# The scalar engine's loop over the latent-attention heads, and the waits the tensor engine makes before scoring a head

A Trainium2 kernel in raw Bass, reviewed for correctness before it was run.

## The reference

~~~python
import math
import jax, jax.numpy as jnp
from jax import lax
import numpy as np
D_MODEL = 1024
BATCH = 1
SEQ = 512
DEPTH = 1
CONV_CH = D_MODEL // 2
CONV_WIDTH = 31
MLA_HEADS = 8
QK_NOPE = D_MODEL // 16
QK_ROPE = D_MODEL // 32
V_DIM = D_MODEL // 16
Q_LORA = 3 * D_MODEL // 8
KV_LORA = D_MODEL // 4
N_BRANCH = 2
IN_COLS = 2 * CONV_CH + Q_LORA + KV_LORA + QK_ROPE + N_BRANCH * D_MODEL
MEM_LEN = 256
X_HEADS = 4
X_HEAD_DIM = D_MODEL // 8
D_FF = 4 * D_MODEL
Q_BLOCK = 128
ROPE_THETA = 10000.0
EPS = 1e-6
def rms_norm(x, g):
    xf = x.astype(jnp.float32)
    y = xf * lax.rsqrt(jnp.mean(xf * xf, axis=-1, keepdims=True) + EPS)
    return (y * g.astype(jnp.float32)).astype(x.dtype)
def layer_norm(x, g, b):
    xf = x.astype(jnp.float32)
    mu = jnp.mean(xf, axis=-1, keepdims=True)
    var = jnp.mean(jnp.square(xf - mu), axis=-1, keepdims=True)
    y = (xf - mu) * lax.rsqrt(var + EPS)
    return (y * g.astype(jnp.float32) + b.astype(jnp.float32)).astype(x.dtype)
def rope_tables(positions):
    half = QK_ROPE // 2
    inv_freq = ROPE_THETA ** (-jnp.arange(half, dtype=jnp.float32) / half)
    ang = positions.astype(jnp.float32)[..., None] * inv_freq
    return jnp.cos(ang), jnp.sin(ang)
def apply_rope(t, cos, sin):
    half = t.shape[-1] // 2
    t1, t2 = t[..., :half], t[..., half:]
    c, s = cos.astype(t.dtype), sin.astype(t.dtype)
    return jnp.concatenate([t1 * c - t2 * s, t2 * c + t1 * s], axis=-1)
def conformer_conv(conv_in, conv_w, conv_b, ln_g, ln_b, w_conv_out):
    a, gt = jnp.split(conv_in, 2, axis=-1)
    z = a * jax.nn.sigmoid(gt)
    rhs = conv_w.astype(z.dtype).reshape(CONV_WIDTH, 1, CONV_CH)
    z = lax.conv_general_dilated(
        z, rhs, window_strides=(1,), padding=[(CONV_WIDTH - 1, 0)],
        dimension_numbers=("NWC", "WIO", "NWC"), feature_group_count=CONV_CH)
    z = z + conv_b
    z = layer_norm(z, ln_g, ln_b)
    z = jax.nn.silu(z)
    return z @ w_conv_out
def mla_attention(c_q, c_kv, k_rope_raw, cos, sin, q_norm_g, w_uq, kv_norm_g, w_ukv, w_mla_out):
    B, S, _ = c_q.shape
    q = rms_norm(c_q, q_norm_g) @ w_uq
    q = q.reshape(B, S, MLA_HEADS, QK_NOPE + QK_ROPE)
    q_nope, q_rope = q[..., :QK_NOPE], q[..., QK_NOPE:]
    q_rope = apply_rope(q_rope, cos[:, :, None, :], sin[:, :, None, :])
    kv = rms_norm(c_kv, kv_norm_g) @ w_ukv
    kv = kv.reshape(B, S, MLA_HEADS, QK_NOPE + V_DIM)
    k_nope, v = kv[..., :QK_NOPE], kv[..., QK_NOPE:]
    k_rope = apply_rope(k_rope_raw, cos, sin)
    scale = (QK_NOPE + QK_ROPE) ** -0.5
    n_blk = S // Q_BLOCK
    qn = (q_nope * scale).reshape(B, n_blk, Q_BLOCK, MLA_HEADS, QK_NOPE).transpose(1, 0, 2, 3, 4)
    qr = (q_rope * scale).reshape(B, n_blk, Q_BLOCK, MLA_HEADS, QK_ROPE).transpose(1, 0, 2, 3, 4)
    key_idx = jnp.arange(S)
    neg = jnp.finfo(jnp.float32).min
    def attend(args):
        qn_b, qr_b, blk = args
        s = jnp.einsum("bqhd,bkhd->bhqk", qn_b, k_nope, preferred_element_type=jnp.float32)
        s = s + jnp.einsum("bqhr,bkr->bhqk", qr_b, k_rope, preferred_element_type=jnp.float32)
        q_idx = blk * Q_BLOCK + jnp.arange(Q_BLOCK)
        mask = key_idx[None, :] <= q_idx[:, None]
        s = jnp.where(mask[None, None], s, neg)
        p = jax.nn.softmax(s, axis=-1).astype(v.dtype)
        return jnp.einsum("bhqk,bkhd->bqhd", p, v)
    o = lax.map(attend, (qn, qr, jnp.arange(n_blk)))
    o = o.transpose(1, 0, 2, 3, 4).reshape(B, S, MLA_HEADS * V_DIM)
    return o @ w_mla_out
def memory_cross_attention(u, mem_n, w_xq, w_xkv, w_xo):
    B, S, _ = u.shape
    q = (u @ w_xq).reshape(B, S, X_HEADS, X_HEAD_DIM) * (X_HEAD_DIM ** -0.5)
    kv = (mem_n @ w_xkv).reshape(B, MEM_LEN, 2, X_HEADS, X_HEAD_DIM)
    k, v = kv[:, :, 0], kv[:, :, 1]
    s = jnp.einsum("bqhd,bkhd->bhqk", q, k, preferred_element_type=jnp.float32)
    p = jax.nn.softmax(s, axis=-1).astype(v.dtype)
    o = jnp.einsum("bhqk,bkhd->bqhd", p, v).reshape(B, S, X_HEADS * X_HEAD_DIM)
    return o @ w_xo
def first_inputs(seed: int = 0) -> dict:
    key = jax.random.key(seed)
    ks = jax.random.split(key, 32)
    f32 = jnp.float32
    def w(k, shape, fan_in):
        return jax.random.normal(k, shape, f32) * (fan_in ** -0.5)
    def gain(k, shape):
        return 1.0 + 0.02 * jax.random.normal(k, shape, f32)
    L = DEPTH
    x = jax.random.normal(ks[0], (BATCH, SEQ, D_MODEL), f32)
    mem = jax.random.normal(ks[1], (BATCH, MEM_LEN, D_MODEL), f32)
    offsets = jax.random.randint(ks[2], (BATCH, 1), 0, 4096, dtype=jnp.int32)
    positions = offsets + jnp.arange(SEQ, dtype=jnp.int32)[None, :]
    return {
        "x": x,
        "mem": mem,
        "positions": positions,
        "norm_mix_g": gain(ks[3], (L, D_MODEL)),
        "w_in": w(ks[4], (L, D_MODEL, IN_COLS), D_MODEL),
        "conv_w": w(ks[5], (L, CONV_WIDTH, CONV_CH), CONV_WIDTH),
        "conv_b": 0.02 * jax.random.normal(ks[6], (L, CONV_CH), f32),
        "conv_ln_g": gain(ks[7], (L, CONV_CH)),
        "conv_ln_b": 0.02 * jax.random.normal(ks[8], (L, CONV_CH), f32),
        "w_conv_out": w(ks[9], (L, CONV_CH, D_MODEL), CONV_CH),
        "q_norm_g": gain(ks[10], (L, Q_LORA)),
        "w_uq": w(ks[11], (L, Q_LORA, MLA_HEADS * (QK_NOPE + QK_ROPE)), Q_LORA),
        "kv_norm_g": gain(ks[12], (L, KV_LORA)),
        "w_ukv": w(ks[13], (L, KV_LORA, MLA_HEADS * (QK_NOPE + V_DIM)), KV_LORA),
        "w_mla_out": w(ks[14], (L, MLA_HEADS * V_DIM, D_MODEL), MLA_HEADS * V_DIM),
        "w_out": w(ks[15], (L, D_MODEL, D_MODEL), D_MODEL),
        "norm_xattn_g": gain(ks[16], (L, D_MODEL)),
        "norm_mem_g": gain(ks[17], (L, D_MODEL)),
        "w_xq": w(ks[18], (L, D_MODEL, X_HEADS * X_HEAD_DIM), D_MODEL),
        "w_xkv": w(ks[19], (L, D_MODEL, 2 * X_HEADS * X_HEAD_DIM), D_MODEL),
        "w_xo": w(ks[20], (L, X_HEADS * X_HEAD_DIM, D_MODEL), X_HEADS * X_HEAD_DIM),
        "norm_mlp_g": gain(ks[21], (L, D_MODEL)),
        "w_mlp1": w(ks[22], (L, D_MODEL, D_FF), D_MODEL),
        "w_mlp2": w(ks[23], (L, D_FF, D_MODEL), D_FF),
        "final_norm_g": gain(ks[24], (D_MODEL,)),
    }
def first_block(x, mem, positions, norm_mix_g, w_in, conv_w, conv_b, conv_ln_g, conv_ln_b,
              w_conv_out, q_norm_g, w_uq, kv_norm_g, w_ukv, w_mla_out, w_out,
              norm_xattn_g, norm_mem_g, w_xq, w_xkv, w_xo, norm_mlp_g, w_mlp1, w_mlp2,
              final_norm_g):
    cos, sin = rope_tables(positions)
    B, S, _ = x.shape
    cut = np.cumsum([2 * CONV_CH, Q_LORA, KV_LORA, QK_ROPE]).tolist()
    h = x
    for l in range(DEPTH):
        u = rms_norm(h, norm_mix_g[l])
        proj = u @ w_in[l]
        conv_in, c_q, c_kv, k_rope_raw, gate_logits = jnp.split(proj, cut, axis=-1)
        conv_out = conformer_conv(conv_in, conv_w[l], conv_b[l], conv_ln_g[l], conv_ln_b[l],
                                  w_conv_out[l])
        mla_out = mla_attention(c_q, c_kv, k_rope_raw, cos, sin, q_norm_g[l], w_uq[l],
                                kv_norm_g[l], w_ukv[l], w_mla_out[l])
        gates = jax.nn.sigmoid(gate_logits).reshape(B, S, N_BRANCH, D_MODEL)
        merged = gates[:, :, 0] * conv_out + gates[:, :, 1] * mla_out
        h = h + merged @ w_out[l]
        u = rms_norm(h, norm_xattn_g[l])
        mem_n = rms_norm(mem, norm_mem_g[l])
        h = h + memory_cross_attention(u, mem_n, w_xq[l], w_xkv[l], w_xo[l])
        u = rms_norm(h, norm_mlp_g[l])
        h = h + jnp.square(jax.nn.relu(u @ w_mlp1[l])) @ w_mlp2[l]
    return rms_norm(h, final_norm_g)
CHUNK = 128
A_WIDTH = D_MODEL
A_GROUPS = 8
A_GROUP_DIM = A_WIDTH // A_GROUPS
N_HEADS = 16
HEAD_DIM = 64
B_WIDTH = N_HEADS * HEAD_DIM
DILATED_PATTERNS = ((128, 1), (512, 4), (2048, 16))
BLOCK = 128
N_BRANCHES = 2
NEG_INF = -1e30
IN_COLS_2 = 3 * A_WIDTH + 4 * B_WIDTH + N_BRANCHES * D_MODEL
def rmsnorm(x, g):
    xf = x.astype(jnp.float32)
    y = xf * lax.rsqrt(jnp.mean(xf * xf, axis=-1, keepdims=True) + EPS)
    return (y * g.astype(jnp.float32)).astype(x.dtype)
def chunked_spatial_gating(u, v, w_s, b_s, g_v):
    Bn, S, _ = v.shape
    v = rmsnorm(v, g_v)
    vc = v.reshape(Bn, S // CHUNK, CHUNK, A_GROUPS, A_GROUP_DIM)
    causal = jnp.tril(jnp.ones((CHUNK, CHUNK), dtype=bool))
    w = jnp.where(causal[None], w_s, 0).astype(v.dtype)
    mixed = jnp.einsum('gts,bcsgd->bctgd', w, vc) + b_s.T[None, None, :, :, None]
    return u * mixed.reshape(Bn, S, A_WIDTH)
def dilated_pattern(q, k, v, slopes, window, dilation):
    Bn, H, S, Dh = q.shape
    L = S // dilation
    nback = window // dilation
    nb = -(-L // BLOCK)
    pad = nb * BLOCK - L
    def to_blocks(t):
        t = t.reshape(Bn, H, L, dilation, Dh).transpose(0, 1, 3, 2, 4)
        t = jnp.pad(t, ((0, 0), (0, 0), (0, 0), (0, pad), (0, 0)))
        return t.reshape(Bn, H, dilation, nb, BLOCK, Dh)
    qb, kb, vb = to_blocks(q), to_blocks(k), to_blocks(v)
    def with_prev(t):
        prev = jnp.pad(t, ((0, 0), (0, 0), (0, 0), (1, 0), (0, 0), (0, 0)))[:, :, :, :-1]
        return jnp.concatenate([prev, t], axis=4)
    kw, vw = with_prev(kb), with_prev(vb)
    qpos = jnp.arange(BLOCK)[:, None] + BLOCK
    kpos = jnp.arange(2 * BLOCK)[None, :]
    dist = qpos - kpos
    key_idx = (jnp.arange(nb)[:, None, None] - 1) * BLOCK + kpos[None]
    valid = (dist >= 0) & (dist <= nback) & (key_idx >= 0)
    s = jnp.einsum('bhrnqd,bhrnkd->bhrnqk', qb, kw) * (Dh ** -0.5)
    s = s - slopes[None, :, None, None, None, None] * (dist * dilation).astype(jnp.float32)
    s = jnp.where(valid[None, None, None], s, NEG_INF)
    m = jnp.max(s, axis=-1)
    p = jnp.exp(s - m[..., None])
    l = jnp.sum(p, axis=-1)
    o = jnp.einsum('bhrnqk,bhrnkd->bhrnqd', p, vw) / l[..., None]
    def from_blocks(t):
        t = t.reshape(Bn, H, dilation, nb * BLOCK, *t.shape[5:])[:, :, :, :L]
        t = jnp.moveaxis(t, 2, 3)
        return t.reshape(Bn, H, S, *t.shape[4:])
    return from_blocks(o), from_blocks(m), from_blocks(l)
def dilated_attention(q, k, v):
    Bn, S, _ = q.shape
    heads = lambda t: t.astype(jnp.float32).reshape(Bn, S, N_HEADS, HEAD_DIM).transpose(0, 2, 1, 3)
    qh, kh, vh = heads(q), heads(k), heads(v)
    slopes = 2.0 ** (-8.0 * jnp.arange(1, N_HEADS + 1, dtype=jnp.float32) / N_HEADS)
    outs = [dilated_pattern(qh, kh, vh, slopes, w, d) for (w, d) in DILATED_PATTERNS]
    m_all = jnp.max(jnp.stack([m for (_, m, _) in outs]), axis=0)
    alphas = [l * jnp.exp(m - m_all) for (_, m, l) in outs]
    num = sum(a[..., None] * o for a, (o, _, _) in zip(alphas, outs))
    o = num / sum(alphas)[..., None]
    return o.transpose(0, 2, 1, 3).reshape(Bn, S, B_WIDTH).astype(q.dtype)
def second_inputs(seed: int = 0) -> dict:
    key = jax.random.key(seed)
    ks = jax.random.split(key, 10)
    f32 = jnp.float32
    x = jax.random.normal(ks[0], (BATCH, SEQ, D_MODEL), f32)
    g_norm = 1.0 + 0.05 * jax.random.normal(ks[1], (DEPTH, D_MODEL), f32)
    w_in = jax.random.normal(ks[2], (DEPTH, D_MODEL, IN_COLS_2), f32) * D_MODEL ** -0.5
    w_s = jax.random.normal(ks[3], (DEPTH, A_GROUPS, CHUNK, CHUNK), f32) * CHUNK ** -0.5
    b_s = 1.0 + 0.1 * jax.random.normal(ks[4], (DEPTH, A_GROUPS, CHUNK), f32)
    g_v = 1.0 + 0.05 * jax.random.normal(ks[5], (DEPTH, A_WIDTH), f32)
    w_proj_a = jax.random.normal(ks[6], (DEPTH, A_WIDTH, D_MODEL), f32) * A_WIDTH ** -0.5
    w_proj_b = jax.random.normal(ks[7], (DEPTH, B_WIDTH, D_MODEL), f32) * B_WIDTH ** -0.5
    w_out = jax.random.normal(ks[8], (DEPTH, D_MODEL, D_MODEL), f32) * D_MODEL ** -0.5
    g_final = 1.0 + 0.05 * jax.random.normal(ks[9], (D_MODEL,), f32)
    return {"x": x, "g_norm": g_norm, "w_in": w_in, "w_s": w_s, "b_s": b_s, "g_v": g_v,
            "w_proj_a": w_proj_a, "w_proj_b": w_proj_b, "w_out": w_out, "g_final": g_final}
def second_block(x, g_norm, w_in, w_s, b_s, g_v, w_proj_a, w_proj_b, w_out, g_final):
    splits = [A_WIDTH, 2 * A_WIDTH, 3 * A_WIDTH,
              3 * A_WIDTH + B_WIDTH, 3 * A_WIDTH + 2 * B_WIDTH,
              3 * A_WIDTH + 3 * B_WIDTH, 3 * A_WIDTH + 4 * B_WIDTH]
    for layer in range(DEPTH):
        h = rmsnorm(x, g_norm[layer])
        proj = h @ w_in[layer]
        a_u, a_v, a_gate, q, k, v, b_gate, gate_logits = jnp.split(proj, splits, axis=-1)
        y_a = chunked_spatial_gating(jax.nn.gelu(a_u), jax.nn.gelu(a_v),
                                     w_s[layer], b_s[layer], g_v[layer]) * jax.nn.silu(a_gate)
        y_b = dilated_attention(q, k, v) * jax.nn.silu(b_gate)
        g_a, g_b = jnp.split(jax.nn.sigmoid(gate_logits), N_BRANCHES, axis=-1)
        merged = g_a * (y_a @ w_proj_a[layer]) + g_b * (y_b @ w_proj_b[layer])
        x = x + merged @ w_out[layer]
    return rmsnorm(x, g_final)
def setup_inputs(seed=0):
    out = dict(first_inputs(seed))
    for name, value in second_inputs(seed + 1).items():
        if name != "x":
            out[name + "_2"] = value
    return out
def reference(
    x, mem, positions, norm_mix_g, w_in, conv_w, conv_b, conv_ln_g, conv_ln_b, w_conv_out,
    q_norm_g, w_uq, kv_norm_g, w_ukv, w_mla_out, w_out, norm_xattn_g, norm_mem_g, w_xq, w_xkv,
    w_xo, norm_mlp_g, w_mlp1, w_mlp2, final_norm_g, g_norm_2, w_in_2, w_s_2, b_s_2, g_v_2,
    w_proj_a_2, w_proj_b_2, w_out_2, g_final_2,
):
    x = first_block(
        x, mem, positions, norm_mix_g, w_in, conv_w, conv_b, conv_ln_g, conv_ln_b, w_conv_out,
        q_norm_g, w_uq, kv_norm_g, w_ukv, w_mla_out, w_out, norm_xattn_g, norm_mem_g, w_xq,
        w_xkv, w_xo, norm_mlp_g, w_mlp1, w_mlp2, final_norm_g,
    )
    return second_block(
        x, g_norm_2, w_in_2, w_s_2, b_s_2, g_v_2, w_proj_a_2, w_proj_b_2, w_out_2, g_final_2,
    )
_drawn_inputs = setup_inputs
def setup_inputs(seed=0):
    import zlib
    import numpy as np
    out = dict(_drawn_inputs(seed))
    spreads = {}
    factors = {'norm_mix_g': 6.6,
     'conv_b': 3.83,
     'conv_ln_g': 6.507,
     'conv_ln_b': 7.825,
     'q_norm_g': 8.0,
     'kv_norm_g': 8.0,
     'norm_xattn_g': 8.0,
     'norm_mem_g': 8.0,
     'norm_mlp_g': 8.065,
     'final_norm_g': 2.682,
     'b_s_2': 8.232,
     'g_v_2': 25.124}
    for name, (base, spread) in spreads.items():
        noise = np.random.default_rng([zlib.crc32(name.encode()), seed]).standard_normal(out[name].shape)
        drawn = base * np.exp(spread * noise) if base else spread * noise
        out[name] = __import__('jax').numpy.asarray(drawn.astype(out[name].dtype))
    for name, factor in factors.items():
        out[name] = (out[name] * factor).astype(out[name].dtype)
    return out
~~~

## The kernel before

This version deadlocked:

~~~text
DeadlockException: Deadlock detected!
simulate(): machine quiescent with 19 timeline(s) still parked — deadlock:
  core 0 I-1012: parked on SemWait { wait: SyncWait { sync_type: semaphore, id: 145, ant_name: Some("tap_done"), wait_mode: sem_ge_imm, wait_value: Some(128), wait_reg: None }, receive_overhead_ns: 8 }
  core 0 I-1870: parked on DeviceAcquire { device: Engine { engine: PE, component: WAIT_STAGE }, role: OTHER, parts: DeviceParts { mask: 65535, mode: 0 } }
  core 0 I-1870: parked on SemWait { wait: SyncWait { sync_type: semaphore, id: 150, ant_name: Some("probs_scaled"), wait_mode: sem_ge_reg, wait_value: None, wait_reg: Some("PE_tmp_1830") }, receive_overhead_ns: 29 }
  core 0 I-1872: parked on DeviceAcquire { device: Engine { engine: PE, component: WAIT_STAGE }, role: OTHER, parts: DeviceParts { mask: 65535, mode: 0 } }
  core 0 I-228: parked on SemWait { wait: SyncWait { sync_type: semaphore, id: 119, ant_name: Some("lo_made"), wait_mode: sem_ge_imm, wait_value: Some(47), wait_reg: None }, receive_overhead_ns: 0 }
  core 0 I-5448: parked on SemWait { wait: SyncWait { sync_type: semaphore, id: 116, ant_name: Some("swapped_landed"), wait_mode: sem_ge_reg, wait_value: None, wait_reg: Some("Activation_tmp_5445") }, receive_overhead_ns: 4 }
  core 0 I-7507: parked on SemWait { wait: SyncWait { sync_type: semaphore, id: 118, ant_name: Some("hi_made"), wait_mode: sem_ge_imm, wait_value: Some(47), wait_reg: None }, receive_overhead_ns: 7 }
[cut]
~~~

Parts that the change does not touch are left out, as marked.

~~~python
from contextlib import ExitStack
import numpy as np
import concourse.bass as bass
from concourse import mybir
F32 = mybir.dt.float32
F32R = mybir.dt.float32r
I32 = mybir.dt.int32
ALU = mybir.AluOpType
ACT = mybir.ActivationFunctionType
AX_X = mybir.AxisListType.X
P = 128
S = 512
D = 1024
DT = D // P
QT = S // P
MEM = 256
CONV = 512
CT = CONV // P
TAPS = 31
PAD = TAPS - 1
HEADS = 8
NOPE, ROPE, VD = 64, 32, 64
QLORA, KVLORA = 384, 256
XH, XD = 4, 128
FF = 4096
EPS = 1e-6
BIG = 1e30
PAIRS = 8
GELU_A = 0.044715
GELU_C = 0.7978845608028654
LINEAR_Q_SCALE = -float((NOPE + ROPE) ** -0.5)
CROSS_Q_SCALE = -float(XD ** -0.5)
DILATED_Q_SCALE = -0.125
VECS = [("norm_mix_g", 8), ("conv_b", 4), ("conv_ln_g", 4), ("conv_ln_b", 4), ("q_norm_g", 3), ("kv_norm_g", 2),
        ("norm_xattn_g", 8), ("norm_mem_g", 8), ("norm_mlp_g", 8), ("final_norm_g", 8), ("g_norm_2", 8),
        ("g_v_2", 8), ("g_final_2", 8)]
COL, NVEC = {}, 0
# ... lines 38 to 40 left out
PHASES = [("latent", 6, 6), ("conv", 8, 8), ("heads", 32, 32), ("mla_out", 4, 8), ("conv_out", 4, 8),
# ... lines 42 to 48 left out
NORMS = [("mix", 0), ("q", 3), ("kv", 2), ("conv", 4), ("mem", 8), ("xattn", 8), ("mlp", 8), ("second", 0),
         ("final", 0), ("gate_v", 0), ("out", 8)]
ADDED = ["q", "kv", "conv", "mem", "xattn", "mlp", "out"]
NORM_NO = {n: k for k, (n, _) in enumerate(NORMS)}
BROADCAST = ["q", "kv", "conv", "mem", "mlp", "second", "final"]
BC_NO = {n: k for k, n in enumerate(BROADCAST)}
# ... lines 55 to 62 left out
SPLITS = [("mix", 8, 0), ("q", 3, 1), ("kv", 2, 1), ("xattn", 8, 0), ("mlp", 8, 0), ("raw", 8, 0),
# ... lines 64 to 68 left out
NORMED_IN = ((0,), (1,), (2,), (3,), (4,), (5, 6), (7,), ())
COUNTS = {n: (c, j) for n, c, j in PHASES}
NCONST = 4 + 16
SEL_MADE = 7
ROUND = 1.5 * 2.0 ** 23
TWO_PI = (6.28125, 0.00193500518798828125, 2 * np.pi - 6.28125 - 0.00193500518798828125)
TWO_PI = tuple(float(v) for v in TWO_PI)
def chunk_size(c):
    k = c - CHUNK0["heads"]
    return 1024 if not 0 <= k < COUNTS["heads"][0] else (3 * P, 2 * P, 1024, 1024)[k % 4]
class Idx:
    def __init__(self, static, per=0, i=None):
        self.static, self.per, self.i = static, per, i
    def __add__(self, k):
        return Idx(self.static + k, self.per, self.i)
    def times(self, m, k=0):
        v = self.static * m + k
# ... lines 86 to 94 left out
def build(nc, a, out):
    ctx = ExitStack()
    with ctx:
        def sem(name):
            return ctx.enter_context(nc.semaphore(name))
        def sb(name, shape, dt=F32, stack=ctx):
            return stack.enter_context(nc.sbuf_tensor(name, shape, dt))
        def bank(name):
            return ctx.enter_context(nc.psum_tensor(name, [P, 512], F32))
# ... lines 104 to 121 left out
        st.enter_context(nc.sbuf_tensor("low_half", [P, 16 * S], F32))
# ... lines 123 to 125 left out
        s2.close()
        gates = sb("gates", [P, 16, S], stack=st)
        st.close()
        st = ExitStack()
# ... lines 130 to 201 left out
        atok = sb("atok", [P, QT, P])
        cq = gates[:, 11:16, :]
        acc, z = conv[:, 0:CT, 0:S], conv[:, 1:CT + 1, :]
        ws, bsb = ya[:, PAIRS - 1, 0:P], ya[:, PAIRS - 1, P:2 * P]
# ... lines 206 to 210 left out
        TOTAL = {"q": pt[:, 0:S], "kv": vtok[:].rearrange("p q d -> p (q d)")}
# ... lines 212 to 269 left out
        def wait(eng, s, v):
            if not isinstance(v, int) or v > 0:
                eng.wait_ge(s, v)
        def now(eng, v):
            return v if isinstance(v, int) else eng.snap(eng.to_reg(v))
        def phase(name, per_c=0, per_j=0, i=None):
            return Idx(CHUNK0[name], per_c, i), Idx(JOB0[name], per_j, i)
        def col(name, k=0):
            return cols[:, COL[name] + k:COL[name] + k + 1]
# ... lines 279 to 287 left out
        BC_READ = {n: (u_made, NORMED0[n] + k) for n, k in (("q", 3), ("kv", 2))}
        BC_READ.update(conv=(y_norm, CT), mem=(mem_scaled, 1), mlp=(mlp_scaled, 1), second=(rbc_made, 1),
                       final=(x1_made, DT))
        NTOK = {"mem": MEM}
        WIDTH = {"q": QLORA, "kv": KVLORA, "conv": CONV}
        NTILES = dict(NORMS)
        SPLIT_TILES = {n: k for n, k, _ in SPLITS}
        SLOTS = {"mlp": (qt, kt)}
        KEYS = [P * (q + 1) for q in range(QT)]
        LOFF = [0, 128, 384, 768]
        SBANK = [(0, 0), (0, 128), (1, 0), (2, 0)]
        SCORES_AT = [1, 1, 2, 3]
        FIRST, SECOND = [tr[0], tr[0], tr[1], ob], [sc[0], sc[0], sc[1], sc[2]]
        TURNED = ([(tr[0], 0), (tr[1], 0), (ob, 0), (tr[1], 384)], [(sc[0], 0), (sc[1], 0), (sc[2], 0), (sc[2], 256)])
        WEIGHTS = ([qt[:, 0:512], kt[:, 0:384], pts[:, 0:256], kt[:, 384:512]],
                   [pt[:, 0:512], pt[:, 512:896], pts[:, 256:512], pts[:, 512:640]])
        FIRST_WEIGHTS = ([pa[:, 0:512], pa[:, 512:896], pa[:, 896:1152], pa[:, 1152:1280]],
# ... lines 305 to 307 left out
        def _(sp):
            def view(w):
                return w.rearrange("(k p) m -> p k m", p=P)
            def place(c, k, m):
                at = now(sp, (c + -1).v())
                if not isinstance(at, int):
                    sp.wait_ge(lo_made, 1)
                wait(sp, lo_made, at)
                return raw[:, c.slot(2), 0:k * m].rearrange("p (k m) -> p k m", k=k)
            def load(c, w, first, k, m):
                src = view(w)[:, :, bass.ds(now(sp, first), m)]
                sp.dma_start(place(c, k, m), src).then_inc(raw_landed[c.slot(2)], 16)
            def load_rope(c, w, first, rope, k):
                half = ROPE // 2
                src, second, front = (view(w)[:, :, bass.ds(now(sp, at), n)] for at, n in
                                      ((first, 96), (rope + half, half), (rope, half)))
                dst = place(c, k, P)
# ... lines 325 to 327 left out
            def stream(name, w, first, k, m):
                with sp.Fori(0, COUNTS[name][0] // 4) as i:
                    c, _ = phase(name, 4, 0, i)
                    for n in range(4):
# ... lines 332 to 346 left out
            load_rope(c + 5, w_in, rope0 - NOPE, rope0, DT)
            with sp.Fori(0, 2) as i:
                c, _ = phase("conv", 4, 0, i)
                for m in range(4):
                    load(c + m, w_in, (m % 2) * CONV + (m // 2) * P + (2 * P) * i, DT, P)
            with sp.Fori(0, HEADS) as i:
                c, _ = phase("heads", 4, 0, i)
                load_rope(c, a["w_uq"][0], 96 * i, 96 * i + NOPE, 3)
                load(c + 1, a["w_ukv"][0], P * i, 2, P)
# ... lines 356 to 368 left out
            for half in range(2):
                stream(f"up{half}", a["w_mlp1"][0], half * FF // 2, DT, P)
                with sp.Fori(0, 4) as i:
                    c, _ = phase(f"down{half}", 4, 0, i)
                    for m in range(4):
                        first = half * FF // 2 + (m % 2) * D
                        load(c + m, a["w_mlp2"][0][first:first + D, :], (m // 2) * P + (2 * P) * i, DT, P)
            stream("av", w_in2, D, DT, P)
            with sp.Fori(0, PAIRS) as i:
                c, _ = phase("pairs", 8, 0, i)
                for m, first in enumerate((3, 4, 5, 0, 2, 6, 7, 8)):
# ... lines 380 to 393 left out
        def _(pool):
# ... lines 395 to 432 left out
            pool.wait_ge(sums_cleared, 2)
            with pool.Fori(0, DT) as f:
                for n, (total, part) in enumerate(((sum_h, ta), (sum_x1, tb))):
                    pool.wait_ge(hsq_made, 2 * f + (n + 1))
# ... lines 437 to 439 left out
            pool.wait_ge(sums_cleared, 3)
            with pool.Fori(0, PAIRS) as f:
                pool.wait_ge(gsq_made, f + 1)
                pool.wait_ge(gsq_added, f + 1)
                pool.tensor_tensor(sum_gate, sum_gate, gate_sq, ALU.add).then_inc(gsq_added, 1)
            with pool.Fori(0, PAIRS) as i:
                at = now(pool, 32 * i + 32)
                pool.wait_ge(table_made, 1)
                pool.wait_ge(gating_landed, at)
# ... lines 449 to 452 left out
        def _(pe):
            def products(o, slot, k, m, xh_, xl_, start, stop, w, enter):
                at = slice(k * w + m * P, k * w + (m + 1) * P)
                ins = pe.matmul(o, wh[:, slot, at], xh_, start=start, stop=False)
                if enter:
                    ins.then_inc(chunk_entered, 1)
                pe.matmul(o, wh[:, slot, at], xl_, start=False, stop=False)
                return pe.matmul(o, wl[:, slot, at], xh_, start=False, stop=stop)
            def open_job(j):
                wait(pe, lin_freed[j.slot(2)], j.half())
# ... lines 463 to 558 left out
            for q in range(QT):
                pe.wait_ge(x_landed[q], 16)
            pe.wait_ge(xn_made, QT)
            for f in range(3):
                turn_normed(f)
            c, j = phase("latent")
            for m in range(6):
                if m == 0:
                    job(c, j, DT, uh, ul, before=tiles_of(u_low, U0["mix"]),
                        between={k: lambda k=k: turn_normed(k + 2) for k in range(1, 6)})
                else:
                    job(c + m, j + m, DT, uh, ul)
                if m < 4:
                    turn_bare(2 * m)
                    turn_bare(2 * m + 1)
                if m == 0:
                    pe.wait_ge(taps_landed, 16)
                    for t in range(CT):
                        ins = pe.transpose(tr[1][:, t * 32:t * 32 + TAPS], crows[:, t * P:(t + 1) * P],
                                           ident[0:TAPS, 0:TAPS])
                    ins.then_inc(vec_ready, 1)
                if m == 1:
                    pe.wait_ge(vec_copied, 2)
                if m == 3:
                    sum_total("q")
                if m == 4:
                    broadcast("q")
                if m == 5:
                    sum_total("kv")
            pe.wait_ge(xt_copied, DT)
            c, j = phase("conv")
            for m in range(8):
                job(c + m, j + m, DT, uh, ul)
                if m == 0:
                    evacuated(pe, Idx(JOB0["latent"] + 5))
                    pe.wait_ge(start_made, SEL_MADE)
                    pe.matmul(sc[0][:], sel[64:128, :], logit[64:128, 0:S], start=True, stop=True).then_inc(kr_ready, 1)
                if m == 1:
                    broadcast("kv")
            pe.wait_ge(u_low, U0["kv"] + 2)
            pe.wait_ge(kr_placed, 1)
            def head(c, j, n, p):
                job(c, j, 3, cqh, cql)
                job(c + 1, j + 1, 2, ckh, ckl)
                def score():
                    evacuated(pe, j)
                    freed_ = now(pe, (j + 3).half())
                    pe.wait_ge(lin_freed[(j + 1).slot(2)], freed_)
                    if p:
                        wait(pe, turned_act, n.times(1, 0))
                        wait(pe, turned_dve, n.times(1, 0))
                    scores(n)
                def turn_values():
                    for kb in range(QT):
                        ins = pe.transpose(tr[0][:, kb * VD:(kb + 1) * VD], td[64:128, kb * P:(kb + 1) * P],
                                           ident[64:128, 64:128])
                    ins.then_inc(vtr_ready, 1)
                def turn_first():
                    wait(pe, vtok_placed, n.times(1, 1))
                    turn_rows(n, TURNED[1], (0, 1, 2))
                between = {1: turn_first, 3: lambda: turn_rows(n, TURNED[1], (3,))}
                if p:
                    between[7] = lambda: weigh_both(n, FIRST_WEIGHTS)
                job(c + 2, j + 2, DT, uh, ul, between={2: score, 5: turn_values})
                job(c + 3, j + 3, DT, uh, ul, between=between)
            with pe.Fori(0, HEADS // 2) as i:
                c, j = phase("heads", 8, 8, i)
                head(c, j, Idx(0, 2, i), 0)
                head(c + 4, j + 4, Idx(1, 2, i), 1)
            def sum_conv():
                pe.wait_ge(conv_added, CT - 1)
                pe.wait_ge(turned_act, HEADS)
                pe.matmul(sc[0][:], ones[:], conv_total[:], start=True, stop=True).then_inc(mean_ready, 1)
            c, j = phase("mla_out")
            for m in range(4):
                two_jobs(c + m, j + 2 * m, oh, ol, tiles_of(o_low, 0) if m == 0 else None,
                         {0: sum_conv, 2: lambda: broadcast("conv")}.get(m))
                if m == 1:
                    sum_total("conv")
            c, j = phase("conv_out")
            for m in range(4):
                two_jobs(c + m, j + 2 * m, yh, yl, tiles_of(y_low, 0) if m == 0 else None)
            c, j = phase("w_out")
            for m in range(DT):
                job(c + m, j + m, DT, uh, ul, before=tiles_of(m_low, 0) if m == 0 else None)
                if m == 1:
                    pe.wait_ge(mem_landed, 16)
                for f in ((), (0, 1))[m] if m < 2 else (m,):
                    if f >= 3:
                        pe.wait_ge(mem_low, f - 2)
                    turn_tile(sc[f % 3], lambda q: memtok[:, q, f * P:(f + 1) * P], 2).then_inc(mt_ready, 1)
            def turn_values(hd):
                evacuated(pe, Idx(JOB0["xkv"] + XH + hd))
                wait(pe, xv_placed, hd)
                turn_tile(ob, lambda q: (qt, kt)[hd % 2][:, q * P:(q + 1) * P], 2).then_inc(xvt_ready, 1)
# ... lines 654 to 664 left out
            def x_scores(hd):
                evacuated(pe, Idx(JOB0["xq"] + hd))
                if hd >= 2:
                    pe.wait_ge(xo_low, hd - 1)
# ... lines 669 to 713 left out
            for half in range(2):
                with pe.Fori(1 - half, 4) as i:
                    c, j = phase(f"up{half}", 4, 4, i)
                    for m in range(4):
                        job(c + m, j + m, DT, uh, ul)
                if half == 0:
                    broadcast("mlp")
                with pe.Fori(0, 4) as i:
                    c, j = phase(f"down{half}", 4, 2, i)
                    for m in range(2):
# ... lines 724 to 741 left out
            job(c + 3, j + 3, DT, uh, ul)
            with pe.Fori(1, 2) as i:
                c, j = phase("av", 4, 4, i)
                for m in range(4):
                    job(c + m, j + m, DT, uh, ul)
            def pair(c, j, g, n0, n1):
# ... lines 748 to 759 left out
                def turn_first():
                    pe.wait_ge(vtok_placed, g.times(1, HEADS + 1))
                    turn_rows(n0, TURNED[0], (0, 1, 2))
                job(c + 4, j + 4, DT, vh, vl, between={4: turn_first, 6: lambda: turn_rows(n0, TURNED[0], (3,))})
# ... lines 764 to 788 left out
            job(c + 1, j + 1, DT, vh, vl, between={6: sum_gating})
            with pe.Fori(0, PAIRS - 1) as i:
                c, j = phase("pairs", 8, 8, i)
                pair(c, j, Idx(0, 1, i), Idx(HEADS, 2, i), Idx(HEADS + 1, 2, i))
                job(c + 8, j + 8, DT, vh, vl)
                job(c + 9, j + 9, DT, vh, vl)
            c, j = phase("pairs")
            g = PAIRS - 1
            pair(c + 8 * g, j + 8 * g, Idx(g), Idx(HEADS + 2 * g), Idx(HEADS + 1 + 2 * g))
            def turn_output(f):
                pe.wait_ge(fin_made, f + 1)
# ... lines 800 to 814 left out
        def _(act):
            for q in range(QT):
                act.dma_start(xtok[:, q, :], a["x"][0][q * P:(q + 1) * P, :]).then_inc(x_landed[q], 16)
            def split(c):
# ... lines 819 to 823 left out
                if size == 3 * P or c.static == CHUNK0["latent"] + 5:
                    v = 32 if size != 3 * P else 64 + 8 * (c.static - CHUNK0["heads"])
                    act.wait_ge(swapped_landed, v if c.i is None else v + (8 * c.per) * c.i)
                wait(act, chunk_entered, (c + -2).v())
                act.activation(wh[:, c.slot(4), 0:size], raw[:, c.slot(2), 0:size], ACT.Copy).then_inc(hi_made, 1)
            def read(j):
                act.wait_ge(lin_ready, (j + 1).v())
                return lin[j.slot(2)]
            def to(j, dst, func, rows=slice(0, P), n=S, **kw):
                act.activation(dst, read(j)[rows, 0:n], func, **kw).then_inc(lin_freed[j.slot(2)], 1)
            def square(name, f, src):
# ... lines 835 to 843 left out
            def norm_std(name):
# ... lines 845 to 848 left out
                act.activation(std[:, 0:n], tr[1][:, 0:n], ACT.Sqrt, bias=eps4 if name == "gate_v" else eps,
                               scale=1.0 / WIDTH.get(name, D)).then_inc(std_made, 1)
            def norm_high(name, dst):
                for f in range(SPLIT_TILES[name]):
# ... lines 853 to 855 left out
            def gain_high(dst, src, gain):
                act.activation(dst, src, ACT.Identity, scale=gain).then_inc(u_high, 1)
            def exps(n):
                for q in range(QT):
                    wait(act, logits_made, n.times(4, q + 1 + 1))
                    p = logit[:, LOFF[q]:LOFF[q] + KEYS[q]]
                    act.activation(p, p, ACT.Exp, bias=nmax[:, q:q + 1], scale=-1.0, accum_out=den[:, q:q + 1])\
                        .then_inc(probs_made, 1)
            def o_split(f, at):
                wait(act, ob_ready, f.times(1, 1))
                act.activation(oh[:, at, :], ob[:], ACT.Copy).then_inc(o_high, 1)
# ... lines 867 to 870 left out
            act.activation(small[:, 2:3], eps, ACT.Sqrt)
            def x_deviation(q):
                act.wait_ge(xsq_made, q + 1)
                act.activation(std[:, q:q + 1], x_sq[:, q:q + 1], ACT.Sqrt, bias=eps, scale=1.0 / D)\
                    .then_inc(x_std if q < QT - 1 else std_made, 1)
            for q in range(QT):
                act.wait_ge(x_landed[q], 16)
                wait(act, xsq_made, q)
                act.activation(logit[:, 0:D], xtok[:, q, :], ACT.Square, accum_out=x_sq[:, q:q + 1]).then_inc(xsq_made, 1)
                if q:
                    x_deviation(q - 1)
            x_deviation(QT - 1)
            split(Idx(0))
            act.wait_ge(vec_copied, 1)
            for f in range(DT):
                act.wait_ge(xt_ready, f + 1)
                gain_high(uh[:, f, :], sc[f % 3][:], col("norm_mix_g", f))
            split(Idx(1))
            c, j = phase("latent")
            for m in range(6):
                split(c + (m + 2))
                if m < 5:
                    name, f = ("q", m) if m < 3 else ("kv", m - 3)
                    square(name, f, read(j + m))
                    to(j + m, cq[:, m, :], ACT.Copy)
                if m < 4:
                    for f in (2 * m, 2 * m + 1):
                        act.wait_ge(x_turned, f + 1)
                        act.activation(h[:, f, :], sc[f % 3][:], ACT.Copy).then_inc(xt_copied, 1)
                if m == 3:
                    norm_std("q")
                    act.wait_ge(trig_arg, 1)
                    act.activation(trig[64:128, :], kt[64:128, :], ACT.Sin).then_inc(trig_made, 1)
            norm_high("q", cqh)
            norm_std("kv")
            c, j = phase("conv")
            for m in range(8):
                split(c + (m + 2))
                if m % 2 == 0:
                    to(j + m, z[:, m // 2, PAD:PAD + S], ACT.Copy, scale=0.5)
                else:
                    wait(act, z_made, m // 2 - 1)
                    to(j + m, (logit[:, 512:1024], pt[:, 0:512])[(m // 2) % 2], ACT.Tanh, scale=0.5)
                if m == 2:
                    norm_high("kv", ckh)
            def head(c, j, n, p, g, last=False):
                split(c + 3)
                act.activation(kt[0:64, :], read(j + 1)[0:64, :], ACT.Copy)
                to(j + 1, td[64:128, :], ACT.Copy, rows=slice(64, 128))
                exps(n)
                split(c + 4)
                wait(act, rden_made, n.times(1, 1))
                for q in range(QT):
                    at = logit[:, LOFF[q]:LOFF[q] + KEYS[q]]
                    act.activation(at, at, ACT.Copy, scale=rden[:, q:q + 1]).then_inc(probs_scaled, 1)
                to(j + 2, gates[:, g, :], ACT.Tanh, scale=0.5)
                split(c + 5)
                wait(act, turned_ready, n.times(1, 1))
                act.activation(FIRST_WEIGHTS[p][0], sc[0][:], ACT.Copy)
                act.activation(FIRST_WEIGHTS[p][1], sc[1][:, 0:384], ACT.Copy).then_inc(turned_act, 1)
                split(c + 6)
            split(phase("heads")[0] + 2)
            act.wait_ge(z_made, CT)
            with act.Fori(0, HEADS // 2) as i:
                c, j = phase("heads", 8, 8, i)
                head(c, j, Idx(0, 2, i), 0, 4 * i)
                to(j + 3, gates[:, 4 * i + 1, :], ACT.Tanh, scale=0.5)
                head(c + 4, j + 4, Idx(1, 2, i), 1, 4 * i + 2)
                o_split(Idx(0, 1, i), i)
                to(j + 7, gates[:, 4 * i + 3, :], ACT.Tanh, scale=0.5)
            c, _ = phase("mla_out")
            for t in range(CT):
                act.wait_ge(centred, t + 1)
                square("conv", t, acc[:, t, :])
            split(c + 3)
            norm_std("conv")
            split(c + 4)
            for t in range(CT + 1):
                if t < CT:
                    act.wait_ge(y_norm, t + 1)
                    y = acc[:, t, :]
                    act.activation((qt, kt)[t % 2][:], y, ACT.Identity, bias=hb[:, t:t + 1], scale=0.5)
                    act.activation((ta, tb)[t % 2][:], y, ACT.Tanh, bias=hb[:, t:t + 1], scale=0.5).then_inc(y_tanh, 1)
                if t:
                    act.wait_ge(y_made, t)
                    act.activation(yh[:, t - 1, :], (tc, td)[(t - 1) % 2][:], ACT.Copy).then_inc(y_high, 1)
                if t == 3:
                    split(c + 5)
            c, _ = phase("conv_out")
            for m in range(4):
                split(c + (m + 2))
                for f in (2 * m, 2 * m + 1):
                    act.wait_ge(m_made, f + 1)
                    act.activation(uh[:, f, :], (tc, td)[f % 2][:], ACT.Copy).then_inc(m_high, 1)
            c, j = phase("w_out")
            for m in range(DT):
                split(c + (m + 2))
                act.wait_ge(mt_ready, m + 1)
                square("mem", m, sc[m % 3])
                act.activation(memh[:, m, :], sc[m % 3][:, 0:MEM], ACT.Identity, scale=col("norm_mem_g", m))\
                    .then_inc(mem_high, 1)
                if m:
                    evacuated(act, j + (m - 1))
                    gain_high(xuh[:, m - 1, :], h[:, m - 1, :], col("norm_xattn_g", m - 1))
            evacuated(act, j + (DT - 1))
            gain_high(xuh[:, DT - 1, :], h[:, DT - 1, :], col("norm_xattn_g", DT - 1))
            norm_std("mem")
            c, j = phase("xkv")
            for m in range(8):
                split(c + (m + 2))
                if m < 4:
                    square("xattn", 2 * m, h[:, 2 * m, :])
                    square("xattn", 2 * m + 1, h[:, 2 * m + 1, :])
                else:
                    wait(act, xvt_ready, m - 5)
                    to(j + m, (qt, kt)[m % 2][:, 0:MEM], ACT.Copy, n=MEM)
            norm_std("xattn")
            def x_exps(hd):
                for q in range(QT):
# ... lines 990 to 992 left out
                    act.activation(xp[:, hd % 2, q, :], b[:, (q % 2) * MEM:(q % 2 + 1) * MEM], ACT.Exp,
                                   bias=xnmax[:, k:k + 1], scale=minus_rstd[:, q:q + 1], accum_out=xden[:, k:k + 1]).then_inc(xp_made, 1)
            def x_copied(hd):
                act.wait_ge(xpt_ready, 2 * hd + 1)
# ... lines 997 to 1002 left out
            for m in range(XH):
# ... lines 1004 to 1008 left out
                if m >= 2:
                    x_copied(m - 2)
                to(j + m, xq[:, m, :], ACT.Copy, scale=CROSS_Q_SCALE)
                if m >= 2:
                    x_high(m - 2)
# ... lines 1014 to 1025 left out
            def up(half, trip):
                c, j = phase(f"up{half}", 4, 4, trip)
                f = Idx(16 * half, 4, trip)
                for m in range(4):
                    split(c + (m + 2))
                    to(j + m, (ta, tb)[m % 2][:], ACT.Relu)
                    act.wait_ge(f_sq, f.times(1, m + 1))
                    act.activation(fh[:, 4 * trip + m, :], (tc, td)[m % 2][:], ACT.Copy).then_inc(f_high, 1)
            up(0, 0)
            norm_std("mlp")
            for half in range(2):
                with act.Fori(1 - half, 4) as i:
                    up(half, i)
                with act.Fori(0, 4) as i:
                    c, _ = phase(f"down{half}", 4, 2, i)
                    for m in range(2):
                        split(c + (2 * m + 2))
                        split(c + (2 * m + 3))
                        if half == 1:
                            f = Idx(m, 2, i)
                            grown, added = now(act, f.times(1, DT + 1)), now(act, f.times(2, 1))
                            act.wait_ge(start_made, 2)
                            act.wait_ge(h_added, grown)
                            act.wait_ge(hsq_added, added)
                            src = h[:, f.v(), :]
                            act.activation(uh[:, f.v(), :], src, ACT.Identity, scale=both[:, bass.ds(f.v(), 1)])\
                                .then_inc(u_high, 1)
                            act.activation(ta[:], src, ACT.Square).then_inc(hsq_made, 1)
                            act.activation(tb[:], src, ACT.Square, scale=cols[:, bass.ds(COL["final_norm_g"] + f.v(), 1)])\
                                .then_inc(hsq_made, 1)
            def gelu(j, k):
                act.activation(ta[:], read(j)[:], ACT.Square).then_inc(g_square, 1)
                act.wait_ge(g_poly, k)
                act.activation(ta[:], tb[:], ACT.Tanh, scale=GELU_C * GELU_A).then_inc(g_tanh, 1)
            c, j = phase("av")
            split(c + 2)
# ... lines 1062 to 1069 left out
            for m in range(PAIRS):
# ... lines 1071 to 1076 left out
                for k, f in enumerate(NORMED_IN[m] or (None,)):
# ... lines 1078 to 1080 left out
                    if k == 0:
                        act.wait_ge(g_poly, m + 1)
                        act.activation(ta[:], tb[:], ACT.Tanh, scale=GELU_C * GELU_A).then_inc(g_tanh, 1)
            gating_square(PAIRS - 1)
            split(phase("pairs")[0] + 2)
            act.wait_ge(added_summed, 2)
            norm_std("gate_v")
            with act.Fori(0, PAIRS) as i:
                c, j = phase("pairs", 8, 8, i)
                g, n0, n1 = Idx(0, 1, i), Idx(HEADS, 2, i), Idx(HEADS + 1, 2, i)
                to(j, qt[:], ACT.Copy, scale=DILATED_Q_SCALE)
                split(c + 3)
                split(c + 4)
                to(j + 2, td[:], ACT.Copy)
                split(c + 5)
                exps(n0)
# ... lines 1097 to 1100 left out
                evacuated(act, j + 3)
                act.activation(ta[:], read(j + 4)[:], ACT.Tanh, scale=0.5).then_inc(silu_tanh, 1)
                exps(n1)
                split(c + 7)
                evacuated(act, j + 4)
                act.activation(ta[:], read(j + 5)[:], ACT.Tanh, scale=0.5).then_inc(silu_tanh, 1)
                act.wait_ge(wst_ready, g.times(1, 1))
                act.activation(wst[:], tr[0][:, 0:P], ACT.Copy).then_inc(wst_placed, 1)
                copy_first_keys(n1, 1)
                split(c + 8)
                act.wait_ge(gv_made, g.times(1, 1))
                to(j + 6, av[:, g.v(), :], ACT.Tanh, scale=0.5)
                act.wait_ge(yb_made, g.times(1, 1))
                act.activation(ybh[:, g.v(), :], tc[:], ACT.Copy).then_inc(yb_high, 1)
                split(c + 9)
                to(j + 7, gb[:, g.v(), :], ACT.Tanh, scale=0.5)
                split(c + 10)
            act.wait_ge(lin_ready, JOB0["proj_b"])
# ... lines 1119 to 1145 left out
            for q in (2, 3):
                act.activation(fin[:, q, :], fin[:, q, :], ACT.Copy, scale=rstd[:, q:q + 1]).then_inc(fin_scaled_scalar, 1)
        @block.vector
        def _(dve):
# ... lines 1150 to 1165 left out
            def norm_rstd(name, dst=rstd):
# ... lines 1167 to 1169 left out
                dve.wait_ge(rstd_made, k + 1)
            def diagonal(name, r_, squared=False):
                for q in range(NTOK.get(name, S) // P):
                    at = r_[:, q:q + 1]
# ... lines 1174 to 1194 left out
            def maxima(n, ready=scores_ready, banks=SECOND, scored=None):
                for q in range(QT):
                    at = now(dve, (n if scored is None else scored).times(3, SCORES_AT[q]))
                    dve.wait_ge(pool_made, 2)
                    wait(dve, ready, at)
# ... lines 1200 to 1234 left out
            dve.wait_ge(vec_copied, 1)
            lower(Idx(0))
            for f in range(DT):
                dve.wait_ge(xt_ready, f + 1)
                gain_low(ul[:, f, :], sc[f % 3][:], col("norm_mix_g", f), uh[:, f, :], f + 1)
            lower(Idx(1))
            step(dve.tensor_tensor(both[:], cols[:, COL["final_norm_g"]:COL["final_norm_g"] + DT],
                                   cols[:, COL["g_norm_2"]:COL["g_norm_2"] + DT], ALU.mult))
# ... lines 1243 to 1281 left out
            for m in range(1, 8):
                if m == 2:
                    for k in (3, 4):
                        evacuated(dve, Idx(JOB0["latent"] + k))
                    norm_apply("kv", "kv_norm_g", lambda f: cq[:, 3 + f, :], ckh, ckl)
                lower(c + (m + 2))
# ... lines 1288 to 1295 left out
            dve.wait_ge(pool_made, 2)
            def head(c, j, n, p, run):
                freed(dve.scalar_tensor_tensor(qt[:], read(j)[:], LINEAR_Q_SCALE, trig[:], ALU.mult, ALU.mult), j)
                lower(c + 3)
# ... lines 1300 to 1313 left out
                lower(c + 6)
            def two_heads(c, j, t, n):
                def tap(w):
                    zt, at = z[:, t, w % TAPS:w % TAPS + S], (acc[:, t, :], te[:])[w % 2]
# ... lines 1318 to 1330 left out
                for p, cuts in ((0, (0, 7, 10, 16)), (1, (16, 23, 26, TAPS + 1))):
                    head(c + 4 * p, j + 4 * p, n + p, p, lambda k: [tap(w) for w in range(cuts[k], cuts[k + 1])])
                low(ol[:, t, :], ob[:], oh[:, t, :], o_high, (Idx(t) if isinstance(t, int) else Idx(0, 1, t)).times(1, 1),
                    o_low)
            lower(phase("heads")[0] + 2)
            with dve.Fori(0, CT - 1) as i:
                two_heads(*phase("heads", 8, 8, i), i, Idx(0, 2, i))
            c, j = phase("heads")
            two_heads(c + 8 * (CT - 1), j + 8 * (CT - 1), CT - 1, Idx(2 * (CT - 1)))
            c, j = phase("mla_out")
            def mla_out(f):
                g = gates[:, DT + f, :]
                freed(dve.scalar_tensor_tensor(g, g, 1.0, read(j + f)[:], ALU.add, ALU.mult), j + f)
            mla_out(0)
# ... lines 1345 to 1383 left out
            def merge_low(f, base):
                low(ul[:, f, :], (tc, td)[f % 2][:], uh[:, f, :], m_high, base + f + 1, m_low)
            def add_to_h(f, j, scale=None):
                at = h[:, f, :]
                if scale is None:
                    freed(dve.tensor_tensor(at, read(j)[:], at, ALU.add), j)
                else:
                    freed(dve.scalar_tensor_tensor(at, read(j)[:], scale, at, ALU.mult, ALU.add), j)
            c, j = phase("conv_out")
            for m in range(4):
                lower(c + (m + 2))
                for f in (2 * m, 2 * m + 1):
                    merge(f, j + f, gates, gates[:, DT:2 * DT, :], 0)
            merge_low(DT - 1, 0)
            c, j = phase("w_out")
# ... lines 1399 to 1578 left out
            def mask(n, k):
                dve.wait_ge(logits_made, n.times(4, 1))
                dve.scalar_tensor_tensor(bias[:], dist[:], consts[:, bass.ds(4 + k, 1)], nlog[:], ALU.mult, ALU.add)\
                    .then_inc(bias_made, 1)
                dve.wait_ge(bias_made, (n + (1 - HEADS)).v())
            def scale_probs(n):
                wait(dve, probs_made, n.times(4, 4))
# ... lines 1586 to 1600 left out
            with dve.Fori(0, PAIRS) as i:
# ... lines 1602 to 1611 left out
                maxima(n0, banks=FIRST, scored=g + HEADS)
                dve.wait_ge(vtr_ready, g.times(1, HEADS + 1))
                dve.tensor_copy(vtok[:].rearrange("p q d -> p (q d)"), tr[0][:]).then_inc(vtok_placed, 1)
                scale_probs(n0)
# ... lines 1616 to 1634 left out
                lower(c + 8)
                dve.wait_ge(ob_ready, g.times(1, HEADS // 2 + 1))
                evacuated(dve, j + 5)
                dve.scalar_tensor_tensor(tc[:], ob[:], 0.5, te[:], ALU.mult, ALU.mult).then_inc(yb_made, 1)
# ... lines 1639 to 1677 left out
USED = ["x", "mem", "positions", "norm_mix_g", "w_in", "conv_w", "conv_b", "conv_ln_g", "conv_ln_b", "w_conv_out",
# ... lines 1679 to 1681 left out
def shape_consts():
# ... lines 1683 to 1685 left out
    c[64:, 0] = np.tile(freq, 4)
# ... lines 1687 to 1690 left out
def kernel(**inputs):
# ... lines 1692 to 1697 left out
    for name, v in arrays.items():
        aps[name[3:-5]] = nc.dram_tensor(name, v.shape, mybir.dt.from_np(v.dtype), kind="ExternalInput").ap()
    out = nc.dram_tensor("out_0_dram", (1, S, D), F32, kind="ExternalOutput").ap()
# ... lines 1701 to 1704 left out
~~~

## The change

The scalar engine splits streamed weight chunks into high halves a few chunks ahead of the tensor engine, so a head's code also touches chunks of the next head. The change moves a pair of heads into `two_heads`. It runs three pairs in a hardware loop and writes the fourth with static indices, so that look-ahead into `mla_out` gets that phase's chunk size and waits. On the tensor engine, `score` computes its wait value before it waits for the first linear job to be evacuated. An unused parameter of `head` goes away.

~~~diff
--- before.py
+++ after.py
@@ -600,10 +600,10 @@
             def head(c, j, n, p):
                 job(c, j, 3, cqh, cql)
                 job(c + 1, j + 1, 2, ckh, ckl)
                 def score():
+                    freed_ = now(pe, (j + 3).half())
                     evacuated(pe, j)
-                    freed_ = now(pe, (j + 3).half())
                     pe.wait_ge(lin_freed[(j + 1).slot(2)], freed_)
                     if p:
                         wait(pe, turned_act, n.times(1, 0))
                         wait(pe, turned_dve, n.times(1, 0))
@@ -912,9 +912,9 @@
                     wait(act, z_made, m // 2 - 1)
                     to(j + m, (logit[:, 512:1024], pt[:, 0:512])[(m // 2) % 2], ACT.Tanh, scale=0.5)
                 if m == 2:
                     norm_high("kv", ckh)
-            def head(c, j, n, p, g, last=False):
+            def head(c, j, n, p, g):
                 split(c + 3)
                 act.activation(kt[0:64, :], read(j + 1)[0:64, :], ACT.Copy)
                 to(j + 1, td[64:128, :], ACT.Copy, rows=slice(64, 128))
                 exps(n)
@@ -930,15 +930,19 @@
                 act.activation(FIRST_WEIGHTS[p][1], sc[1][:, 0:384], ACT.Copy).then_inc(turned_act, 1)
                 split(c + 6)
             split(phase("heads")[0] + 2)
             act.wait_ge(z_made, CT)
-            with act.Fori(0, HEADS // 2) as i:
-                c, j = phase("heads", 8, 8, i)
-                head(c, j, Idx(0, 2, i), 0, 4 * i)
-                to(j + 3, gates[:, 4 * i + 1, :], ACT.Tanh, scale=0.5)
-                head(c + 4, j + 4, Idx(1, 2, i), 1, 4 * i + 2)
-                o_split(Idx(0, 1, i), i)
-                to(j + 7, gates[:, 4 * i + 3, :], ACT.Tanh, scale=0.5)
+            def two_heads(c, j, n, f, at):
+                head(c, j, n, 0, 4 * at)
+                to(j + 3, gates[:, 4 * at + 1, :], ACT.Tanh, scale=0.5)
+                head(c + 4, j + 4, n + 1, 1, 4 * at + 2)
+                o_split(f, at)
+                to(j + 7, gates[:, 4 * at + 3, :], ACT.Tanh, scale=0.5)
+            with act.Fori(0, HEADS // 2 - 1) as i:
+                two_heads(*phase("heads", 8, 8, i), Idx(0, 2, i), Idx(0, 1, i), i)
+            c, j = phase("heads")
+            g = HEADS // 2 - 1
+            two_heads(c + 8 * g, j + 8 * g, Idx(2 * g), Idx(g), g)
             c, _ = phase("mla_out")
             for t in range(CT):
                 act.wait_ge(centred, t + 1)
                 square("conv", t, acc[:, t, :])
~~~

## The check

The check is the build for the chip, then a run in the instruction-level simulator with its race detector on. The run must end, and the outputs must be finite and agree with the reference within bounds. The ways it can end:

A. it passes
B. a data race: two accesses to the same memory (SBUF, PSUM or DRAM) that nothing orders, a PSUM bank conflict among them
C. a semaphore race: a wait that different increments can meet, or an increment or clear that is not ordered with a wait and can change what the wait sees
D. deadlock or hang: instructions wait on each other for ever, whether the build finds the cycle, the simulator stops, or the run times out
E. NaN or inf turns up in an output or on the way
F. wrong values: finite, but they differ from the reference by more than the check allows
G. a read of memory that was never written or still holds another tile's data, or an access out of bounds
H. the build refuses the kernel: no space, an operand or instruction that the hardware rules do not allow, or a check of the builder such as low-precision accumulation
I. the chip stops the program with an error

## The review, before the run

**Why the old version stopped.**
- `chunk_size` and the `swapped_landed` branch of `split` are decided at build time from `c.static`.
- In the old four-trip loop, the second head's `split(c + 4)` had static heads-offset 8. It was therefore always a `3 * P` chunk with wait 64 + 8·8 + 64·i.
- At i = 3 that wait is 320. `load_rope` runs once for latent and eight times for heads. The wait values (32, then 64 + 32 per head) imply 32 per run, so the total is 288.
- The chunk really meant was 14 + 32 = 46, the first of `mla_out`.
- The log agrees. ACT sits on `swapped_landed`, another engine on `hi_made` ≥ 47, another on `lo_made` ≥ 47 (chunk 48's load), and PE on `probs_scaled`, which ACT issues after that split. All of these trace to one missing split.

**Swap counts now.**
- Loop trips i = 0..2 wait for 96 + 64i and 128 + 64i. The largest is 256, which is head 6.
- The peeled pair has `c + 24`. Its first head splits offset 28 and waits 64 + 224 = 288, exactly the total.
- Its second head splits offset 32. `0 <= k < 32` is false, so the size is 1024 and there is no swap wait.

**Chunk sequence.**
- Head 7 starts at chunk 42 and splits 45, 46, 47, 48.
- `mla_out` (c = 46) then splits 49, 50, 51, and `conv_out` (c = 50) starts at 52. There is no gap or repeat.
- DVE already peels its last pair (`two_heads(c + 8 * (CT - 1), ...)`), so `lower(46)` also uses 1024. The high and low halves match.

**Slots.**
- `split` waits `chunk_entered` ≥ c − 2, so chunk c − 3 has entered and c − 4 is finished before its slot of four is rewritten.
- `place` waits `lo_made` ≥ c − 1, so raw slot c − 2 is lowered first. The peel changes neither.

**Progress past the heads.**
- PE can run chunks 46 and 47 from ACT's head-7 splits, so `sum_conv` is reachable before ACT blocks on `centred`. It needs `turned_act` = 8, and one increment per head gives 8.
- `split(49)` needs 47 entered chunks and `split(50)` needs 48. Both are reached by PE's first two `mla_out` chunks.
- `norm_std("conv")` follows `sum_total("conv")`, issued after m = 1. No cycle appears in the visible code.

**Indices of the peeled pair.**
- `Idx(2 * g)` is head 6 and `n + 1` is head 7.
- `Idx(g).times(1, 1)` gives `ob_ready` ≥ 4, matching the fourth weighted pair.
- Gate tiles are 12 to 15 and the `oh` tile is 3, both in range.
- `cq` aliases gates 11 to 15. Its readers fed the q and kv products long before ACT writes those tiles, through matmul results ACT has to wait for.

**PE reorder.** `freed_` depends only on the job index, and `now` snaps it. Computing it before `evacuated(pe, j)` leaves both semaphore waits in front of `scores(n)`. `(j + 3).half()` on the slot of j + 1 still means job j + 1 has been freed.

**PSUM banks.** For p = 1, `turned_act` and `turned_dve` ≥ n guard the `sc` banks. For p = 0 the guard must come through the preceding `weigh_both`, whose body is not shown. It is unchanged and the same path ran in earlier trips.

**Python level.** Both callers of `head` drop nothing but the default argument. The new `g` does not leak into `head`, which has its own parameter.

**Numerics and space.** The arithmetic, dtypes and buffers are unchanged.

**Least trust.** The least certain part is the code after `heads`. In the previous run ACT, DVE and PE never reached it, so its races, counts and values on those engines have no evidence from that run. Much of its DVE and Pool side is not visible.

Chances: A 0.70, B 0.07, C 0.04, D 0.08, E 0.01, F 0.06, G 0.02, H 0.01, I 0.01.

Forecast: A.

## The result

The version passed the check. It also gave the right result on a Trainium2 chip.

## Why

**What the earlier run decides.** It ended with an Activation wait on `swapped_landed`, its value held in a register. In the old four-trip loop, the second head of a pair started at static chunk 18, so its `split(c + 4)` had static chunk 22, heads-offset 8. `chunk_size` and the swap branch look only at `c.static`, so this call was a `3 * P` chunk in every trip. Its wait was 64 + 8·8 + 64·i, which is 320 at i = 3.

The wait values step by 32 per `load_rope`: 32 for `latent`, 64 for the first head. At that step, which is read from the waits because the increments are in cut lines, the nine calls shown make 288. The chunk really named at i = 3 is 14 + 32 = 46, the first of `mla_out`, which has no swap.

**Order of the parked waits.**
- The log does not name the engine parked on an immediate `lo_made` ≥ 47. By `place`, the wait fits SP's load of chunk 48, after its `load_rope` loop over the heads. No later `load_rope` call is printed in SP's code.
- In ACT's `head`, the `split(c + 4)` stands before the copies that increment `probs_scaled`. PE's wait on `probs_scaled` therefore depends on ACT.
- For head 7, in DVE's peeled pair, `lower(c + 3)` is chunk 45 and `lower(c + 6)` is chunk 48, so the lowering of chunk 46 falls in the cut lines between them. The wait on `hi_made` ≥ 47 fits it, and ACT's split of 46 is what would raise it.
- SP's 47th `lo_made` comes from lowering chunk 46, so SP depends on DVE, and DVE on ACT.

**Why the new version holds.** The loop now runs i = 0..2. Its largest swap wait is 128 + 64·2 = 256, which is head 6. The peeled pair starts at `c + 8 * g`, chunk 38, with no loop variable. Head 6 splits chunk 42 with offset 28 and waits 64 + 224 = 288, exactly the total. Head 7 splits chunk 46 with offset 32, so `not 0 <= k < 32` gives 1024 and no swap wait.

**Sequence and slots.** Head 7 splits chunks 45 to 48. `mla_out` continues with `c + 3` = 49, then 50 and 51, and `conv_out` starts at 52. No chunk is skipped or split twice. `wait(act, chunk_entered, (c + -2).v())` still guards each of the four `wh` slots.

**Small slips that would break it.**
- Leaving head 7's `split(c + 4)` inside the loop, with its static heads-offset of 8, would bring back the 320.
- Dropping only the swap wait in the old loop would end that wait, but would leave chunk 46 split at 384 of its 1024 columns. PE would then use stale high halves, left in that `wh` slot by an earlier 1024-column chunk. This was not run.
- A wrong `g` would shift the chunk, job and gate indices together. With `g` = 3 the gate tiles are 12 to 15, the `oh` tile is 3 and the `ob_ready` wait is 4.

**The PE reorder.** `freed_` depends on the job index alone. Whichever of the two lines comes first, `evacuated(pe, j)` and the `lin_freed` wait both precede `scores(n)`.

**Not settled.** The two edits were run only together, so no run shows whether the reorder mattered; the arithmetic of the stall does not involve it. The wait on `tap_done` ≥ 128 and the cut part of the listing are not traced here. The phases after the heads are supported by the pass, not by a count of each semaphore.

## On a chip

The chip run gave the right result, but how many runs were made is not shown, and a timing-dependent fault need not appear in one. The Trainium skill's page "DMA: Bandwidth & Descriptors" says that DMAs in flight on one semaphore can satisfy a wait before the earlier one has landed. For the shared `swapped_landed`, the code shown counts against this: `load_rope` calls `place`, whose `lo_made` wait puts the next head's load after the earlier head's first chunk has been split and lowered.

## The review in hindsight

The forecast was right. The deciding step was to work the static offset out per trip: "At i = 3 that wait is 320", set against a total of 288. The review then repeated the sum for the peeled pair and got 288 and a 1024-column chunk. It also checked that DVE already peels its last pair, so both halves of chunk 46 have one size.

One place is thinner than it reads. "All of these trace to one missing split" follows four parked waits and leaves out `tap_done` ≥ 128 and the cut lines. The forecast did not depend on them.

The remark that the p = 0 bank guard "ran in earlier trips" is weak support on its own, since the deadlock message does not show whether the race detector had cleared those trips. The better argument beside it is that this code was not changed.

## What to carry to other kernels

When a loop body looks ahead into the next trip's work, and a size, branch or wait is chosen at build time from a static index, work out the last trip separately: its look-ahead falls into the next phase. Compare the largest wait value of that trip with the sum of the increments that can happen without that wait having passed. When one engine's last trip is already peeled, check that every engine handling the same chunks takes the same size for each chunk of that trip, and that the increments it waits for do come.
